# A change to a kernel

A Trainium2 kernel in Tile for eight cores. Each change is traced through the code before it is run; then its result is given, and at the end why.

## The inputs

From the reference program:

~~~python
D_MODEL = 1024
BATCH = 1
SEQ = 128
DEPTH = 1
DEC_BATCH = 1
DEC_SEQ = 512
PAST_LEN = 128
GRID_W = 64
FFT_GROUPS = 4
FFT_GC = 128
FFT_W = FFT_GROUPS * FFT_GC
SGU_GROUPS = 4
SGU_GC = 128
SGU_W = SGU_GROUPS * SGU_GC
SGU_CHUNK = 128
GLA_H = 4
GLA_DK = 128
GLA_DV = 256
GLA_LR = 16
GLA_GATE_NORM = 16.0
GLA_CHUNK = 64
D_FF = 2816
N_BRANCH = 3
N_ADA = 6
LN_EPS = 1e-5
SPLITS = [FFT_W, SGU_W, SGU_W, GLA_H * GLA_DK, GLA_H * GLA_DK, GLA_H * GLA_DV, GLA_H * GLA_DV, 2 * GLA_LR, N_BRANCH * D_MODEL]
D_IN = sum(SPLITS)
kernel_name = "hybrid_fourier_sgu_gla_diffusion_step"
_first_inputs = setup_float32
_narrow_inputs = setup_float32
~~~

The reference program's inputs, by name, type and shape, before any split over the cores:

~~~text
x_prompt: bfloat16 [1, 128, 1024]
x_sample: bfloat16 [1, 512, 1024]
state_gla: bfloat16 [1, 1, 2, 4, 128, 256]
c: bfloat16 [1, 1024]
c_ctx: bfloat16 [1024]
w_in: bfloat16 [1, 1024, 7712]
b_merge: bfloat16 [1, 3, 1024]
w_fft_out: bfloat16 [1, 512, 1024]
sgu_g: bfloat16 [1, 512]
sgu_ws: bfloat16 [1, 4, 128, 128]
sgu_b: bfloat16 [1, 4, 128]
w_sgu_out: bfloat16 [1, 512, 1024]
gla_w2: bfloat16 [1, 2, 16, 512]
gla_b: bfloat16 [1, 2, 512]
gla_norm_g: bfloat16 [1, 256]
w_gla_out: bfloat16 [1, 1024, 1024]
w_o: bfloat16 [1, 1024, 1024]
ln1_g: bfloat16 [1, 1024]
ln1_b: bfloat16 [1, 1024]
w_ada: bfloat16 [1, 1024, 6144]
b_ada: bfloat16 [1, 6144]
w_up: bfloat16 [1, 1024, 5632]
w_dw: bfloat16 [1, 3, 3, 2816]
b_dw: bfloat16 [1, 2816]
w_down: bfloat16 [1, 2816, 1024]
ln2_g: bfloat16 [1, 1024]
ln2_b: bfloat16 [1, 1024]
~~~

## The kernel

This version passes the check below. Parts that the changes do not touch are left out, as marked.

~~~python
import numpy as np
import concourse.bass as bass
from concourse import mybir
from concourse.libnrt import PhysicalAddress, get_dma_mask_from_physical, logical_to_physical_core_id
ALL = ("core_a", "core_b", "hbm")
PAIR = ("core_a", "core_b")
G8 = [list(range(8))]
BF = mybir.dt.bfloat16
F32 = mybir.dt.float32
A = mybir.AluOpType
ACT = mybir.ActivationFunctionType
EPS = 1e-5
ALPHA = 2.0 ** 0.25
I32 = mybir.dt.int32
def input_shard_spec():
    return {
        "x_prompt": (None, ALL, None),
        "x_sample": (None, ALL, None),
        "c": (None, ALL),
        "c_ctx": (ALL,),
        "w_ada": (None, ALL, None),
        "sgu_ws": (None, PAIR, None, None),
# ... lines 23 to 33 left out
def _consts(b16):
# ... lines 35 to 45 left out
    cc[0, 5] = 1.0
    hi = np.float32(b16(ALPHA))
    cc[:, 6] = np.eye(128) * hi
    cc[:, 7] = np.eye(128) * (ALPHA - hi)
    c = np.arange(128)
    ang = 2 * np.pi * np.outer(c, c) / 128
# ... lines 52 to 56 left out
    a5 = 2 * np.pi * (np.outer(t, t) % 512) / 512
    dft = np.zeros((128, 2, 4, 512), np.float32)
    dft[:, 0] = (np.cos(a5) / np.sqrt(512)).reshape(4, 128, 512).transpose(1, 0, 2)
    dft[:, 1] = (-np.sin(a5) / np.sqrt(512)).reshape(4, 128, 512).transpose(1, 0, 2)
    dfp = np.zeros((128, 2, 128), np.float32)
    dfp[:, 0] = np.cos(ang) / np.sqrt(128)
# ... lines 63 to 69 left out
    for k in range(16):
        oh[k, k, :] = 1.0
    return cc, cs, dft, dfp, rsel, oh
def kernel(tc, ins, outs):
    nc = tc.nc
# ... lines 75 to 77 left out
    def pin(r):
        prev = last.get(r.ins.engine)
        if prev is not None:
            tc.add_manual_dep(
                r.ins, prev, mybir.DependencyInfo(mybir.DependencyClass.NoSync, mybir.DependencyReason.DATA), reason="program order")
        last[r.ins.engine] = r.ins.name
        return r
    class Ordered:
        def __init__(self, eng):
            self.eng = eng
        def __getattr__(self, name):
            f = getattr(self.eng, name)
            def call(*a, **k):
                return pin(f(*a, **k))
            return call
    v_, s_, g_, t_ = [Ordered(e) for e in (nc.vector, nc.scalar, nc.gpsimd, nc.tensor)]
    cc_np, cs_np, dft_np, dfp_np, rsel_np, oh_np = _consts(b16)
    cc_d = nc.inline_tensor(cc_np.astype(b16), name="c_misc")
    cs_d = nc.inline_tensor(cs_np.astype(b16), name="c_cs")
    dft_d = nc.inline_tensor(dft_np.astype(b16), name="c_dft")
    dfp_d = nc.inline_tensor(dfp_np.astype(b16), name="c_dfp")
    rsel_d = nc.inline_tensor(rsel_np.astype(b16), name="c_rsel")
    oh_d = nc.inline_tensor(oh_np.astype(b16), name="c_oh")
    xp = ins["x_prompt"]
    xs = ins["x_sample"]
    w_in = ins["w_in"]
    w_ada = ins["w_ada"]
    with tc.sbuf_pool(name="sb", bufs=1) as sb, tc.psum_pool(name="ps", bufs=1) as ps:
        share = dict(
            xnr="R10b", xT0="ocs", xn0="R2f", ocr="R10b", yr="R10b", hT="R10c", part="R10c",
            rmr1="R8a", dft="R8a", dg="R8a", afr="R5c", h2r0="R5c", ubr="R5d", h2r1="R5d",
            eP0="E0", gel0="E0", eP1="E1", gel1="E1", eN0="E2", gel2="E2", eN1="E3", act0="E3", qT="E4", act1="E4", kT="E5", act2="E5", sm0="sm0", tr="E8", nrm="nrm", ors="E8", rc="E9", mT="E9", fT="E6", afs="E6", o2="E7", ubs="E7",
            w_g0="R2h", w_os0="R2h", w_g1="R2i", w_os1="R2i", w_r="R2j", gb10="R2j", w_f="R2k", gb11="R2k",
            ada1="R4a", ap_="R4a",
            W0="R5a", x1="R5a", W1="R5b", cacc="R5b",
            w_q="R2a", rmr2="R2a", xn2="R2a", w_k="R2b", yo="R2b", m1="R2c", rg="R2d", m2="R2d", accb="R2d",
            sp="R2e", m3="R2e", xs1="R2f",
        )
        def T(shape, dt, name):
            return sb.tile(shape, dt, name=name, tag=share.get(name, name))
        def big(name):
            return ps.tile([128, 1024], F32, tag="big", bufs=2, name=name)
        def sm(name, dt=F32):
            return ps.tile([128, 512] if dt == F32 else [128, 1024], dt, tag="sm", bufs=4, name=name)
        def act(out, in_, func, **k):
            return s_.activation(out, in_, func, **k)
        flight = []
        def ld(dst, src, after=None, limit=3.0):
            r = pin(nc.sync.dma_start(out=dst, in_=src))
            n = dst.dtype_size() if hasattr(dst, "dtype_size") else 2
            row = dst.shape[-1] * n
            tot = n
            for e in dst.shape:
                tot *= e
            est = tot / (330.0 if row >= 512 else 180.0) / 1000.0
            dep, ahead = None, 0.0
            for prev, e in reversed(flight):
# ... lines 135 to 138 left out
            for d in (dep, after):
                if d is not None:
                    tc.add_manual_dep(
                        r.ins, d.ins.name,
                        mybir.DependencyInfo(mybir.DependencyClass.Sync, mybir.DependencyReason.DATA), reason="load order")
            flight.append((r, est))
            return r
        def wcols(dst, w, col, n, k0=0, k1=8, **k):
            ld(dst, w[0, 128 * k0:128 * k1, bass.ds(col, n)].rearrange("(k p) c -> p k c", p=128), **k)
        eps_t = T([128, 1], F32, "eps_t")
        v_.memset(eps_t[:], EPS)
# ... lines 150 to 157 left out
        def first(eng, dst, src):
            pin(eng.dma_start(out=dst, in_=src))
        first(nc.sync, xo[0:64, :], xs[0, :, :])
        first(nc.scalar, xo[64:80, :], xp[0, :, :])
        first(nc.sync, cT[:, 0:1], ins["c"][0, :].rearrange("(p o) -> p o", o=1))
        first(nc.scalar, cT[:, 1:2], ins["c_ctx"][:].rearrange("(p o) -> p o", o=1))
        first(nc.scalar, ident, cc_d[:, 0, :])
        for h in range(2):
# ... lines 166 to 170 left out
        half = pid % 2
        first(nc.scalar, brow[:], ins["b_ada"][0, :].rearrange("(q p) -> q p", p=128))
        w_ulr = T([128, 8, 96], BF, "w_ulr")
        ld(w_ulr[:, :, 64:96], w_in[0, :, 4608:4640].rearrange("(k p) c -> p k c", p=128))
        wcols(w_ulr[:, :, 0:64], w_in, pid * 64 + 512, 64)
        w2t = T([128, 256], BF, "w2t")
        g_.memset(w2t[64:128, :], 0.0)
        vrow = T([4, 128], BF, "vrow")
        CT = (128, 128, 96)
        one_t = T([128, 1], BF, "one_t")
        v_.memset(one_t[:], 1.0)
        def rsqrt_act(dst, var):
            act(dst, var, ACT.Abs_reciprocal_sqrt, bias=eps_t[0:var.shape[0], :])
        def rsqrt_pool(dst, src, pre=1.0):
            v_.tensor_scalar(dst, src, pre, EPS, A.mult, A.add)
            g_.tensor_tensor(dst, dst, mhalf[0:dst.shape[0], 0:dst.shape[1]], A.pow)
        def wide(name, use_big=False):
            if use_big:
                return [(big(name), 0, 640)]
            return [(sm(name + "a"), 0, 512), (sm(name + "b"), 512, 640)]
        def part_of(p, a, b):
            for t, c0, c1 in p:
                if c0 <= a and b <= c1:
                    return t[:, a - c0:b - c0]
            raise AssertionError
        def each(p, f):
            for t, c0, c1 in p:
                f(t[:, 0:c1 - c0], slice(c0, c1))
        def send(col, d, s, sem, **kw):
            inc = col.remote_dma_broadcast_einops(d, s, remote_sem=sem, **kw)
            pin(col.last_trigger)
            return inc
        def exchange(pairs, stream=None, **kw):
            with tc.collective(replica_groups=G8, shared_outs=[d for d, _ in pairs], sems=len(pairs), stream=stream) as col:
                for (d, s), sem in zip(pairs, col.sems):
                    inc = send(col, d, s, sem, **kw)
                    col.wait_inc(sem, inc, acquire=[d])
        def moments(t, name):
            st = T([80, 2, 6], F32, "st_" + name)
            mv = T([80, 2], F32, "mv_" + name)
            for h in range(2):
                v_.bn_stats(st[:, h, :], t[h])
            v_.bn_aggr(mv[:], st[:].rearrange("p a b -> p (a b)"))
            return mv
        mv0 = moments([xo[:, 0:512], xo[:, 512:1024]], "0")
        rs0 = T([80, 1], F32, "rs_0")
# ... lines 217 to 223 left out
        def mods_mm(adat, nq, name):
            pm = sm("pm_" + name)
            for q in range(nq):
                t_.matmul(pm[:, 2 * q:2 * q + 2], lhsT=adat[:, 128 * q:128 * q + 128], rhs=csl[:], start=True, stop=True)
            mo = T([128, nq, 2], F32, "mo_" + name)
            v_.tensor_copy(mo[:], pm[:, 0:2 * nq].rearrange("p (q c) -> p q c", c=2))
            rmr = T([128, 8, nq, 2], F32, "rmr" + name)
            return mo, rmr
        def mods_sum(rmr, nq, boff, name):
            red = T([128, nq, 2], F32, "rd" + name)
            v_.tensor_reduce(red[:], rmr[:].rearrange("p r q c -> p q c r"), mybir.AxisListType.X, A.add)
            v_.tensor_tensor(red[:], red[:], bT[:, boff:boff + nq].unsqueeze(2).to_broadcast([128, nq, 2]), A.add)
            return red
# ... lines 237 to 240 left out
        mo1, rmr1 = mods_mm(ada1, 16, "1")
# ... lines 242 to 265 left out
        w_vv = T([128, 8, 192], BF, "w_vv")
# ... lines 267 to 291 left out
        dft = T([128, 2, 4, 512], BF, "dft")
        ld(dft[:, 0], dft_d[:, 0, :, :])
        ld(dft[:, 1], dft_d[:, 1, :, :])
        ada2 = T([128, 4096], BF, "ada2")
# ... lines 296 to 312 left out
        sc1 = rm1[:, 8:16, :]
        def pmm(p, w, n, k0, k1):
            for k in range(k0, k1):
                for a, b in ((0, 512), (512, 640)):
                    t_.matmul(part_of(p, a, b)[0:n, :], lhsT=w[:, k, :], rhs=hT[:, k, a:b], start=(k == 0), stop=(k == 7))
        def proj(name, w, n=128, use_big=False):
            p = wide(name, use_big)
            pmm(p, w, n, 0, 8)
            return p
        def busy(n, rhs=None):
            pw_ = sm("pw_")
            for _ in range(n):
                t_.matmul(pw_[:, 0:512], lhsT=ident, rhs=cst[:, 0:4, :].rearrange("p a b -> p (a b)") if rhs is None else rhs, start=True, stop=True)
# ... lines 326 to 345 left out
        def vproj(b, mid=None):
            p_v = sm("p_v%d" % b)
            n = 2 if b < 2 else 1
            for i in range(2 * b, 2 * b + n):
                for k in range(8):
                    t_.matmul(p_v[:, 192 * (i % 2):192 * (i % 2) + 192], lhsT=hT[:, k, 128 * i:128 * i + 128], rhs=w_vv[:, k, :], start=(k == 0), stop=(k == 7))
                if mid is not None and i == 2 * b:
                    mid()
            v_.tensor_copy(vvg[:, 2 * b:2 * b + n, :], p_v[:, 0:192 * n].rearrange("p (t f) -> p t f", f=192))
# ... lines 355 to 381 left out
        def ktrans(d):
            pk = sm("pkt", BF)
            for i in range(5):
                t_.transpose(pk[:, 128 * i:128 * i + 128], kg[d][:, 128 * i:128 * i + 128], ident)
            kt_ = T([128, 5, 128], BF, "kgt%d" % d)
            v_.tensor_copy(kt_[:], pk[:, 0:640].rearrange("p (i c) -> p i c", i=5))
            kgt.append(kt_)
# ... lines 389 to 398 left out
        def qgate(d):
            qg.append(T([128, 640], BF, "qg%d" % d))
            v_.tensor_mul(qg[d][:], qT[:], eP[d][:])
        S = [T([128, 10, 128], BF, "S%d" % d) for d in range(2)]
        W = [T([128, 10, 128], F32, "W%d" % d) for d in range(2)]
# ... lines 404 to 422 left out
        def state(d, c, pc):
            if d == 0:
                act(S[d][:, c, :], W[d][:, pc, :], ACT.Copy, scale=dec[d][:, pc:pc + 1])
            else:
                g_.tensor_scalar(S[d][:, c, :], W[d][:, pc, :], dec[d][:, pc:pc + 1], 0.0, A.mult, A.add)
        def scan(n):
            for d in range(2):
                c = n if d == 0 else 7 - n
                o = 512 * (c % 2) + 128 * (c // 2)
                u = pU[d][:, o:o + 128]
                if n == 0:
                    v_.tensor_tensor(W[d][:, c, :], u, s0[:, d, :], A.add)
                else:
                    pc = c - 1 if d == 0 else c + 1
                    state(d, c, pc)
                    v_.scalar_tensor_tensor(W[d][:, c, :], W[d][:, pc, :], dec[d][:, pc:pc + 1], u, A.mult, A.add)
        def intra(d):
            pA = wide("pA%d" % d)
            for i in range(5):
                sl = slice(128 * i, 128 * i + 128)
                t_.matmul(part_of(pA, 128 * i, 128 * i + 128), lhsT=kg[d][:, sl], rhs=qg[d][:, sl], start=True, stop=True)
            return pA
        def mask(d, pA):
            a_ = T([128, 640], BF, "am%d" % d)
            each(pA, lambda p, sl: v_.tensor_tensor(
                a_[:, sl].rearrange("p (i c) -> p i c", c=128), p.rearrange("p (i c) -> p i c", c=128),
                cst[:, 3 + d, :].unsqueeze(1).to_broadcast([128, (sl.stop - sl.start) // 128, 128]), A.mult))
            am.append(a_)
        tg = []
        def gate(n, p_g=None, k0=0):
            p_g = wide("p_g%d" % n) if p_g is None else p_g
            pmm(p_g, w_g[n], 128, k0, 8)
            t = T([128, 640], BF, "tg%d" % n)
            each(p_g, lambda p, sl: act(t[:, sl], p, ACT.Tanh, scale=0.5, bias=vecT[:, n:n + 1]))
            tg.append(t)
# ... lines 458 to 488 left out
        wdT = T([128, 3, 10], F32, "wdT")
        pw = sm("pw", BF)
        t_.transpose(pw[:, 0:128], wsg[:], ident)
        for ct in range(3):
            t_.transpose(pw[0:CT[ct], 128 + 16 * ct:128 + 16 * ct + 10], wdr[:, 128 * ct:128 * ct + CT[ct]], ident[0:10, 0:10])
        t_.transpose(pw[:, 192:196], vrow[:], ident[0:4, 0:4])
        v_.tensor_scalar_mul(vecT[:], pw[:, 192:196], 0.5)
        mo2, rmr2 = mods_mm(ada2, 32, "2")
        exchange([(rmr2[:], mo2[:])], repeat="R p q c -> S p R q c")
        v_.scalar_tensor_tensor(rg[:], tr[:], 1.0, rc[:], A.add, A.mult)
        p_p = wide("p_p")
        for i in range(5):
            t_.matmul(part_of(p_p, 128 * i, 128 * i + 128), lhsT=fT[:, 128 * i:128 * i + 128], rhs=cst2[:], start=True, stop=True)
        fp = T([128, 5, 128], BF, "fp")
        each(p_p, lambda p, sl: act(fp[:, sl.start // 128:sl.stop // 128, :], p.rearrange("p (i c) -> p i c", c=128), ACT.Copy))
        act(wsT[:], pw[:, 0:128], ACT.Copy)
        for ct in range(3):
            act(wdT[0:CT[ct], ct, :], pw[0:CT[ct], 128 + 16 * ct:128 + 16 * ct + 10], ACT.Copy)
        p_o = big("p_o")
        for i in range(5):
            sl = slice(128 * i, 128 * i + 128)
            mm = [(vv[:, i, :], am[0][:, sl], sl), (vv[:, i, :], am[1][:, sl], sl)]
            for c in (2 * i, 2 * i + 1):
                cl = slice(64 * c, 64 * c + 64)
                for d in range(2):
                    first = (c == (0 if d == 0 else 7)) if c < 8 else (c == (8 if d == 0 else 9))
                    if first and c >= 8:
                        continue
                    lt = s0[:, d, :] if first else S[d][:, c, :]
                    mm.append((lt, qg[d][:, cl], cl))
            for n, (lt, rh, osl) in enumerate(mm):
                t_.matmul(p_o[:, osl], lhsT=lt, rhs=rh, start=(n == 0), stop=(n == len(mm) - 1), skip_group_check=True)
        ocs = T([128, 640], BF, "ocs")
        CUT = ((0, 384), (384, 640))
        for c0, c1 in CUT:
            v_.scalar_tensor_tensor(ocs[:, c0:c1], p_o[:, c0:c1], vecT[:, 3:4], rg[:, c0:c1], A.mult, A.mult)
        o2 = T([128, 640], BF, "o2")
        act(o2[:], p_o[:, 0:640], ACT.Square)
        ocr = T([128, 8, 640], BF, "ocr")
        exchange([(ocr[:, :, c0:c1], ocs[:, c0:c1]) for c0, c1 in CUT], "o", repeat="R (p m) f -> S (R p) m f", sizes=dict(m=8))
        p_a = wide("p_a")
        for i in range(4):
            for e in range(2):
                t_.matmul(part_of(p_a, 0, 512)[0:64], lhsT=fp[:, i, 64 * e:64 * e + 64], rhs=dft[:, e, i, :], start=(i == 0 and e == 0), stop=(i == 3 and e == 1))
        for e in range(2):
            t_.matmul(part_of(p_a, 512, 640)[0:64], lhsT=fp[:, 4, 64 * e:64 * e + 64], rhs=dfp[:, e, :], start=(e == 0), stop=(e == 1))
        p_s = sm("p_s")
        for i in range(5):
            t_.matmul(p_s[:, i:i + 1], lhsT=o2[:, 128 * i:128 * i + 128], rhs=one_t[:], start=True, stop=True)
# ... lines 538 to 544 left out
        afs = T([64, 640], BF, "afs")
        each(p_a, lambda p, sl: act(afs[:, sl], p[0:64], ACT.Copy))
        sss = T([128, 5], F32, "sss")
        v_.tensor_copy(sss[:], p_s[:, 0:5])
        ssr = T([128, 8, 5], F32, "ssr")
        exchange([(ssr[:], sss[:])], "s", repeat="R p f -> S p R f")
        afr = T([128, 4, 640], BF, "afr")
        exchange([(afr[:], afs[:])], "a", repeat="R (p m) f -> S (R p) m f", sizes=dict(m=4))
        def rowgate(n, c, gr):
            pb = big("pb%d%d" % (n, c))
            for k in range(8):
                t_.matmul(pb[:, 128 * k:128 * k + 128], lhsT=oh[:, 8 * c + k, :], rhs=gr[:], start=True, stop=True)
            return pb
        def rowgate_c(n, off):
            gc = T([128, 2, 8], BF, "gc%d" % n)
            v_.tensor_copy(gc[:], rm2[:, off:off + 8, :].rearrange("p k c -> p c k"))
            return gc
        def rowgate_t(gcs):
            pg = sm("pgT", BF)
            for n, gc in enumerate(gcs):
                t_.transpose(pg[0:16, 128 * n:128 * n + 128], gc[:].rearrange("p c k -> p (c k)"), ident)
            return [pg[0:16, 128 * n:128 * n + 128] for n in range(len(gcs))]
        def rowgate_r(n, pg, mul):
            gr = T([16, 128], BF, "gr%d" % n)
            v_.tensor_scalar_mul(gr[:], pg, mul)
            return gr
        rm2 = mods_sum(rmr2, 32, 16, "2")
        gc1, gc2 = rowgate_c(0, 0), rowgate_c(1, 24)
        for i in range(5):
            v_.tensor_scalar(vg[:, i, :], vg[:, i, :], vmv[:, i, 0:1], vrs[:, i:i + 1], A.subtract, A.mult)
        gate(0)
        act(uT[:], ul[0:64, :], ACT.Gelu_apprx_tanh)
        vn = T([128, 5, 64], BF, "vn")
        v_.tensor_tensor(vn[:], vg[:], sgg[:].unsqueeze(1).to_broadcast([128, 5, 64]), A.mult)
        pg1, pg2 = rowgate_t([gc1, gc2])
        gr1, gr2 = rowgate_r(0, pg1, 0.5), rowgate_r(1, pg2, 1.0)
        p_m = big("p_m")
        for i in range(5):
            sl = slice(128 * i, 128 * i + 128)
            t_.matmul(p_m[0:64, sl], lhsT=vn[:, i, :], rhs=wsT[:], start=(i % 4 == 0), stop=False, skip_group_check=True)
        for i, n in ((0, 4), (4, 1)):
            t_.matmul(
                p_m[0:64, 128 * i:128 * i + 128 * n], lhsT=cst[0:1, 5, 0:64], rhs=sgb[0:1, :].unsqueeze(1).to_broadcast([1, n, 128]),
                start=False, stop=True, skip_group_check=True)
        s4 = T([128, 4, 5], F32, "s4")
        rst = T([128, 4, 5], F32, "rst")
        ss4 = ssr[:].rearrange("p (h s) i -> p h s i", s=2)
        v_.tensor_tensor(s4[:], ss4[:, :, 0, :], ss4[:, :, 1, :], A.add)
        rsqrt_pool(rst[:].rearrange("p h i -> p (h i)"), s4[:].rearrange("p h i -> p (h i)"), 1.0 / 256)
        ubs = T([64, 640], BF, "ubs")
        u_sent = v_.tensor_tensor(ubs[:], p_m[0:64, 0:640], uT[:], A.mult)
        ubr = T([128, 4, 640], BF, "ubr")
        exchange([(ubr[:], ubs[:])], "v", repeat="R (p m) f -> S (R p) m f", sizes=dict(m=4))
        for d in range(2):
            b = 9 if d == 0 else 8
            g_.tensor_scalar(fin[:, d, :], W[d][:, b, :], dec[d][:, b:b + 1], 0.0, A.mult, A.add)
        lnv = {}
        for nm in ("ln1_g", "ln1_b", "ln2_g", "ln2_b"):
            lnv[nm] = T([80, 1024], BF, nm)
            ld(lnv[nm][:], ins[nm][0:1, :].to_broadcast([80, 1024]), after=u_sent)
        w_ua = T([128, 8, 352], BF, "w_ua")
        w_ug = T([128, 8, 352], BF, "w_ug")
        for w, off in ((w_ua, 0), (w_ug, 2816)):
            for h in range(2):
                wcols(w[:, 4 * h:4 * h + 4, :], ins["w_up"], pid * 352 + off, 352, 4 * h, 4 * h + 4)
        w_dn = T([128, 3, 1024], BF, "w_dn")
        for ct in range(3):
            ld(w_dn[0:CT[ct], ct, :], ins["w_down"][0, 128 * ct:128 * ct + CT[ct], :])
        def yout(name, w, src, nk, cuts, use_big=False):
            p = wide(name, use_big)
            for a, b in cuts:
                for j in range(nk):
                    t_.matmul(part_of(p, a, b), lhsT=w[:, j, :], rhs=src[:, j, a:b], start=(j == 0), stop=(j == nk - 1))
            return p
        def owned(f, t, a, b):
            if a >= 512:
                f(t[:, a:b], slice(a, b), lambda x: x)
            else:
                f(t[:, 0:512].rearrange("p (i s j) -> p s i j", i=4, s=8)[:, a // 64:b // 64], slice(a, b), lambda x: x.rearrange("p (s i j) -> p s i j", i=4, j=16))
        m1 = T([128, 640], BF, "m1")
        m2 = T([128, 640], BF, "m2")
# ... lines 626 to 629 left out
        v_.tensor_copy(
            rsb[:].rearrange("p i (h q) -> p h i q", h=4),
            rst[:].unsqueeze(3).to_broadcast([128, 4, 5, 32]))
        w_os = [T([128, 1024], BF, "w_os%d" % c) for c in range(2)]
        def out_rows(c):
            v_.tensor_mul(w_os[c][:], w_o[:], rowgate(0, c, gr1)[:, :])
        out_rows(0)
        p_g = wide("p_g2")
        pmm(p_g, w_g[2], 128, 0, 4)
        p_b = big("p_b")
        for i in range(5):
            t_.matmul(p_b[:, 128 * i:128 * i + 128], lhsT=rsb[:, i, :], rhs=ident, start=True, stop=True)
        ors = T([128, 640], BF, "ors")
        act(ors[:], p_b[:, 0:640], ACT.Copy)
        def rescale(n):
            c0, c1 = CUT[n]
            for eng, m0, m1_ in ((g_, 6, 8), (v_, 0, 6)):
                o = ocr[:, m0:m1_, c0:c1]
                eng.tensor_tensor(o, o, ors[:, c0:c1].unsqueeze(1).to_broadcast([128, m1_ - m0, c1 - c0]), A.mult)
        rescale(0)
        rescale(1)
        gate(2, p_g, 4)
        out_rows(1)
        ya = yout("ya", w_fo, afr, 4, ((0, 512), (512, 640)))
        each(ya, lambda p, sl: v_.scalar_tensor_tensor(m1[:, sl], tg[0][:, sl], 1.0, p, A.add, A.mult))
        yb = yout("yb", w_so, ubr, 4, ((0, 512), (512, 640)))
        each(yb, lambda p, sl: v_.scalar_tensor_tensor(m2[:, sl], tg[1][:, sl], 1.0, p, A.add, A.mult))
        v_.tensor_tensor(m1[:], m1[:], m2[:], A.add)
        def base(p, x):
            for h in range(2):
                t_.matmul(p[h][0:80, :], lhsT=ident[0:80, 0:80], rhs=x[:, 512 * h:512 * h + 512], start=True, stop=False)
            return p
        for a, b in ((0, 384), (384, 512), (512, 640)):
            yc = (big if a == 0 else sm)("yc%d" % a)
            for j in range(8):
                t_.matmul(yc[:, 0:b - a], lhsT=w_go[:, j, :], rhs=ocr[:, j, a:b], start=(j == 0), stop=(j == 7))
            v_.scalar_tensor_tensor(m3[:, a:b], tg[2][:, a:b], 1.0, yc[:, 0:b - a], A.add, A.mult)
            owned(lambda d, sl, o: v_.tensor_tensor(d, o(m3[:, sl]), o(m1[:, sl]), A.add), mT, a, b)
            if a == 384:
                p_x = base([sm("p_x0"), sm("p_x1")], xo)
        x1s = T([80, 1024], BF, "xs1")
        pds = {}
        def start(nm, g, hs, new, partial):
            for h in hs:
                t = new("pd_%s%d%d" % (nm, g[0], h))
                for n, i in enumerate(g):
                    pds[i, h] = t[:, 512 * n:512 * n + 512]
            for h in hs:
                for i in g:
                    partial(pds[i, h], i, h, 0)
        def rscatter(nm, stream, p, steps, partial, middle):
            part = T([128, 5, 1024], BF, "part")
            rsv = T([128, 5, 1024], BF, "rsv")
            with tc.collective(replica_groups=G8, shared_outs=[rsv[:]], sems=5, stream=stream) as col:
                for g, hs, new in steps:
                    if new is not None:
                        start(nm, g, hs, new, partial)
                        continue
                    for i in g:
                        for h in range(2):
                            partial(pds[i, h], i, h, 1)
                    for i in g:
                        v_.tensor_copy(part[:, i, 0:512], pds[i, 0])
                        act(part[:, i, 512:1024], pds[i, 1], ACT.Copy)
                        inc = send(col, rsv[:, i, :], part[:, i, :], col.sems[i], rearrange="R (S j) n -> S (R j) n", sizes=dict(j=16))
                        col.wait_inc(col.sems[i], inc, acquire=[rsv[:, i, :]])
            p = middle(p)
            for i in range(5):
                for h in range(2):
                    t_.matmul(p[h][0:80, :], lhsT=rsel[:, i, :], rhs=rsv[:, i, 512 * h:512 * h + 512], start=False, stop=(i == 4))
            return [t[0:80, :] for t in p]
        def partial1(p, i, h, part):
            if part == 0:
                t_.matmul(p, lhsT=mT[:, 128 * i:128 * i + 128], rhs=w_os[i // 4][:, 512 * h:512 * h + 512], start=True, stop=True)
        sc2 = T([128, 8, 2], F32, "sc2")
        yr = T([128, 5, 1024], BF, "yr")
        def middle1(p):
            v_.tensor_scalar_add(sc2[:], rm2[:, 16:24, :], 1.0)
            for i in range(5):
                v_.memset(yr[:, i, :], 0.0)
            busy(3)
            return p
        B2 = (0, 1)
        p_x = rscatter("p_x", "r", p_x, (
            ((0,), B2, sm), ((1, 2), B2, big), ((0,), B2, None), ((3,), B2, sm), ((1, 2), B2, None),
            ((4,), B2, big), ((3,), B2, None), ((4,), B2, None)), partial1, middle1)
        PT = ((3, 4, 5), (1, 3, 4, 5), (3, 4, 5))
        dg = T([128, 3, 9, 128], BF, "dg")
        for ct in range(3):
            n = CT[ct]
            for tp in PT[ct]:
                g_.tensor_scalar(dg[0:n, ct, tp, 0:n], ident[0:n, 0:n], wdT[0:n, ct, tp:tp + 1], 0.0, A.mult, A.add)
        ap_ = T([128, 3, 10, 66], BF, "ap_")
        pp_ = T([128, 3, 130], BF, "pp_")
        g_.memset(ap_[:], 0.0)
        g_.memset(pp_[:], 0.0)
        class Affine:
            def __init__(self, p, gname, bname, name, out):
                self.p, self.g, self.b, self.name, self.out = p, lnv[gname], lnv[bname], name, out
                self.mv = moments(p, name)
                self.nrm = T([80, 1024], BF, "nrm")
                self.nm = T([80, 1], F32, "nm_" + name)
                self.rs = T([80, 1], F32, "rs_" + name)
                self.nb = T([80, 1], F32, "nb_" + name)
                rsqrt_act(self.rs[:], self.mv[:, 1:2])
            def neg(self):
                v_.tensor_scalar_mul(self.nm[:], self.mv[:, 0:1], -1.0)
                act(self.nb[:], self.nm[:], ACT.Copy, scale=self.rs[:])
                act(self.nrm[:, 512:1024], self.p[1], ACT.Identity, scale=self.rs[:], bias=self.nb[:])
            def one(self, c, n):
                sl = slice(c, c + n)
                v_.scalar_tensor_tensor(self.nrm[:, sl], self.p[0][:, sl], self.mv[:, 0:1], self.g[:, sl], A.subtract, A.mult)
            def two(self, c, n):
                sl = slice(c, c + n)
                v_.scalar_tensor_tensor(self.out[:, sl], self.nrm[:, sl], self.rs[:], self.b[:, sl], A.mult, A.add)
            def mul(self, c, n):
                sl = slice(c, c + n)
                v_.tensor_tensor(self.nrm[:, sl], self.nrm[:, sl], self.g[:, sl], A.mult)
            def add(self, c, n):
                sl = slice(c, c + n)
                v_.tensor_tensor(self.out[:, sl], self.nrm[:, sl], self.b[:, sl], A.add)
        x1 = T([80, 1024], BF, "x1")
        f1 = Affine(p_x, "ln1_g", "ln1_b", "a", x1)
        f1.neg()
        f1.one(0, 512)
        f1.two(0, 512)
        f1.mul(512, 512)
        st2 = T([80, 2, 6], F32, "st_b")
        v_.bn_stats(st2[:, 0, :], x1[:, 0:512])
        f1.add(512, 512)
        v_.bn_stats(st2[:, 1, :], x1[:, 512:1024])
        mv2 = T([80, 2], F32, "mv_b")
        rs2 = T([80, 1], F32, "rs_b")
        v_.bn_aggr(mv2[:], st2[:].rearrange("p a b -> p (a b)"))
        gb2 = []
        for c in range(2):
            gb2.append(T([128, 1024], BF, "gb1%d" % c))
            act(gb2[c][:], rowgate(1, c, gr2)[:, :], ACT.Copy)
        rsqrt_act(rs2[:], mv2[:, 1:2])
        act(x1s[:], x1[:], ACT.Copy, scale=ALPHA)
        xn2 = T([80, 1024], BF, "xn2")
        for h in range(2):
            sl = slice(512 * h, 512 * h + 512)
            v_.tensor_scalar(xn2[:, sl], x1[:, sl], mv2[:, 0:1], rs2[:], A.subtract, A.mult)
        h2 = [T([128, 4, 80], BF, "h2%d" % h) for h in range(2)]
        h2r = [T([128, 8, 4, 80], BF, "h2r%d" % h) for h in range(2)]
        with tc.collective(replica_groups=G8, shared_outs=[h2r[0][:], h2r[1][:]], sems=2) as col:
            for h in range(2):
                pt2 = sm("pt2", BF)
                for k in range(4):
                    t_.transpose(pt2[:, 80 * k:80 * k + 80], xn2[:, 512 * h + 128 * k:512 * h + 128 * k + 128], ident[0:80, 0:80])
                pv = pt2[:, 0:320].rearrange("p (k t) -> p k t", k=4)
                tok = ((0, slice(0, 64)), (1, slice(64, 80)))
                th = T([128, 4, 80], BF, "th%d" % h)
                for c, sl in tok:
                    v_.tensor_tensor(th[:, :, sl], pv[:, :, sl], sc2[:, 4 * h:4 * h + 4, c].unsqueeze(2).to_broadcast([128, 4, sl.stop - sl.start]), A.mult)
                for c, sl in tok:
                    v_.tensor_tensor(h2[h][:, :, sl], th[:, :, sl], rm2[:, 8 + 4 * h:12 + 4 * h, c].unsqueeze(2).to_broadcast([128, 4, sl.stop - sl.start]), A.add)
                inc = send(col, h2r[h][:], h2[h][:], col.sems[h], repeat="R p k f -> S p R k f")
                col.wait_inc(col.sems[h], inc, acquire=[h2r[h][:]])
        def up(p, w, ct, k0, k1):
            n = CT[ct]
            for k in range(k0, k1):
                lt = w[:, k, 128 * ct:128 * ct + n]
                r = h2r[k // 4][:, :, k % 4, :]
                for a, b, t0, t1 in ((0, 512, 0, 64), (512, 640, 64, 80)):
                    t_.matmul(part_of(p, a, b)[0:n, :], lhsT=lt, rhs=r[:, :, t0:t1], start=(k == 0), stop=(k == 7))
        fir = T([128, 2, 8, 128], BF, "fir")
        exchange([(fir[:], fin[:])], "s", repeat="R p d v -> S p d R v")
        for d in range(2):
            nc.sync.dma_start(
                out=outs[2][0, 0, d, :, :, :].rearrange("h k v -> k h v"),
                in_=fir[:, d, :, :].rearrange("p (h s) v -> p h (s v)", s=2))
        busy(7)
        w_ds = [w_dn, T([128, 3, 1024], BF, "w_ds1")]
        for c in (1, 0):
            for q in range(3):
                g_.tensor_tensor(w_ds[c][0:CT[q], q, :], w_dn[0:CT[q], q, :], gb2[c][0:CT[q], :], A.mult)
        actv, gel = [], []
        cacc = T([128, 2, 512], F32, "cacc")
        accb = T([128, 2, 512], BF, "accb")
        p_ua, p_ug = {}, {}
        def padded(ct):
            n = CT[ct]
            act(ap_[0:n, ct, 1:9, 1:65], part_of(p_ua[ct], 0, 512)[0:n].rearrange("p (r c) -> p r c", r=8), ACT.Copy)
            act(pp_[0:n, ct, 1:129], part_of(p_ua[ct], 512, 640)[0:n], ACT.Copy)
        def shifted(ct, tp):
            dy, dx = tp // 3, tp % 3
            return ap_[0:CT[ct], ct, dy:dy + 8, dx:dx + 64]
        def taps(ct, middle=None):
            n = CT[ct]
            todo = [tp for tp in range(9) if tp not in PT[ct]]
            acc = cacc[0:n, ct % 2, :].rearrange("p (r c) -> p r c", r=8)
            for q, tp in enumerate(todo):
                w = wdT[0:n, ct, tp:tp + 1]
                if q == 0:
                    v_.tensor_scalar_mul(acc, shifted(ct, tp), w)
                else:
                    d = acc if q < len(todo) - 1 else accb[0:n, ct % 2, :].rearrange("p (r c) -> p r c", r=8)
                    v_.scalar_tensor_tensor(d, shifted(ct, tp), w, acc, A.mult, A.add)
                if q == 2 and middle is not None:
                    middle()
        def conv(ct, between=None):
            n = CT[ct]
            p_c = wide("p_c%d" % ct)
            for q, tp in enumerate(PT[ct]):
                t_.matmul(part_of(p_c, 0, 512)[0:n, :], lhsT=dg[0:n, ct, tp, 0:n], rhs=shifted(ct, tp), start=(q == 0), stop=False)
            for dx in range(3):
                t_.matmul(part_of(p_c, 512, 640)[0:n, :], lhsT=dg[0:n, ct, 3 + dx, 0:n], rhs=pp_[0:n, ct, dx:dx + 128], start=(dx == 0), stop=(dx == 2))
            if between is not None:
                between()
            t_.matmul(part_of(p_c, 0, 512)[0:n, :], lhsT=ident[0:n, 0:n], rhs=accb[0:n, ct % 2, :], start=False, stop=True)
            gel.append(T([128, 640], BF, "gel%d" % ct))
            actv.append(T([128, 640], BF, "act%d" % ct))
            each(p_c, lambda p, sl: act(gel[ct][0:n, sl], p[0:n, :], ACT.Gelu_apprx_tanh, bias=wdT[0:n, ct, 9:10]))
        def glu(ct):
            n = CT[ct]
            for a, b in ((0, 512), (512, 640)):
                owned(lambda d, sl, o: v_.tensor_tensor(d, o(gel[ct][0:n, sl]), o(part_of(p_ug[ct], a, b)[0:n]), A.mult), actv[ct][0:n, :], a, b)
        p_ua[0], p_ug[0], p_ua[1] = wide("p_ua0"), wide("p_ug0", True), wide("p_ua1")
        up(p_ua[0], w_ua, 0, 0, 4)
        up(p_ug[0], w_ug, 0, 0, 4)
        up(p_ua[1], w_ua, 1, 0, 2)
        up(p_ua[0], w_ua, 0, 4, 8)
        padded(0)
        taps(0)
        up(p_ug[0], w_ug, 0, 4, 8)
        up(p_ua[1], w_ua, 1, 2, 8)
        padded(1)
        p_ug[1] = wide("p_ug1", True)
        up(p_ug[1], w_ug, 1, 0, 8)
        conv(0)
        taps(1, lambda: glu(0))
        p_ua[2] = wide("p_ua2")
        up(p_ua[2], w_ua, 2, 0, 8)
        padded(2)
        conv(1)
        taps(2, lambda: glu(1))
        p_ug[2] = wide("p_ug2", True)
        up(p_ug[2], w_ug, 2, 0, 8)
        def partial2(p, i, h, part):
            sl = slice(512 * h, 512 * h + 512)
            for ct in ((0, 1), (2,))[part]:
                n = CT[ct]
                t_.matmul(p, lhsT=actv[ct][0:n, 128 * i:128 * i + 128], rhs=w_ds[i // 4][0:n, ct, sl], start=(ct == 0), stop=(ct == 2))
        conv(2, lambda: start("p_y", (0,), B2, sm, partial2))
        glu(2)
        act(warm[:], eps_t[:], ACT.Abs_reciprocal_sqrt)
        p_y = rscatter("p_y", "r", None, (
            ((1, 2), (0,), big), ((3,), B2, sm), ((0,), B2, None), ((1, 2), (1,), big), ((1, 2), B2, None),
            ((4,), B2, sm), ((3,), B2, None), ((4,), B2, None)), partial2, lambda p: base([sm("p_y0"), sm("p_y1")], x1s))
        yo = T([80, 1024], BF, "yo")
        f2 = Affine(p_y, "ln2_g", "ln2_b", "c", yo)
        f2.one(0, 256)
        f2.neg()
        f2.two(0, 256)
        f2.one(256, 256)
        f2.two(256, 256)
        f2.mul(512, 256)
        f2.mul(768, 256)
        f2.add(512, 256)
        f2.add(768, 256)
        with tc.collective(replica_groups=G8, shared_outs=[yr[:]], sems=4) as col:
            for arm in tc.SwitchCoreId([mybir.EngineType.Pool], n=128):
                r = arm.logical % 8
# ... lines 895 to 898 left out
                for h in range(4):
                    c = slice(256 * h, 256 * h + 256)
                    for d, sl in ((yr[64 * (r % 2):64 * (r % 2) + 64, r // 2, c], slice(0, 64)), (yr[16 * r:16 * r + 16, 4, c], slice(64, 80))):
                        col.remote_dma(d, yo[sl, c], remote_sem=col.sems[h], pid=pa.pnc, routing_id=pa.rid, dma_engine_mask=mask_of[r])
                if r == 0:
                    for h in range(4):
                        col.wait_inc(col.sems[h], 2 * sum(bin(m).count("1") for m in mask_of), acquire=[yr[:, :, 256 * h:256 * h + 256]])
        for h in range(4):
            c = slice(256 * h, 256 * h + 256)
            (nc.scalar if h % 2 else nc.sync).dma_start(out=outs[1][0, :, c].rearrange("(i p) d -> p i d", p=128), in_=yr[:, 0:4, c])
            (nc.sync if h % 2 else nc.scalar).dma_start(out=outs[0][0, :, c], in_=yr[:, 4, c])
~~~

## The check

Each version is built for the chip and then run in the instruction-level simulator with its race detector on. The run must end, and the outputs must be finite and agree with the reference within bounds. A version can fail by a data race, a semaphore race, a deadlock, NaN or inf, wrong values, a read of memory that it has not written, or a refusal by the build. The simulator fills memory that was never written with NaN and refuses most reads of bytes that still belong to an earlier tile. Tile gives a tile its slot at its first write; tiles of one tag take their slots in the order in which the code first writes them, while other ready work may be reordered; a deadlock over slots is found when the kernel is built. The race detector takes semaphore waits and drains, with what follows from them, as order. Queue order serves between TensorE's matmuls and transposes, except in the row-tile case below; on another engine it does not order a compute instruction's write after an earlier compute instruction's read, whatever the distance. It also counts as data races, when nothing orders them, two engines on one PSUM bank and 32-partition quadrant, reads included; two matmuls from different row tiles of one tiling mode into one bank and quadrant; and two Pool instructions in which different Q7 cores both read or both write the same 16 partitions, the cores being counted from each operand's start partition. A wait on an engine's compute instruction covers its earlier compute instructions. Most reads of SBUF or PSUM bytes last written under another tensor's name are refused, padding included.

## Change 1, to the kernel above

~~~diff
--- before.py
+++ after.py
@@ -105,7 +105,7 @@
     with tc.sbuf_pool(name="sb", bufs=1) as sb, tc.psum_pool(name="ps", bufs=1) as ps:
         share = dict(
             xnr="R10b", xT0="ocs", xn0="R2f", ocr="R10b", yr="R10b", hT="R10c", part="R10c",
-            rmr1="R8a", dft="R8a", dg="R8a", afr="R5c", h2r0="R5c", ubr="R5d", h2r1="R5d",
+            w_uas="ada2", w_ugs0="w_vv", w_ugs1="S0", h2pr="R2h", rmr1="R8a", dft="R8a", dg="R8a", afr="R5c", h2r0="R5c", ubr="R5d", h2r1="R5d",
             eP0="E0", gel0="E0", eP1="E1", gel1="E1", eN0="E2", gel2="E2", eN1="E3", act0="E3", qT="E4", act1="E4", kT="E5", act2="E5", sm0="sm0", tr="E8", nrm="nrm", ors="E8", rc="E9", mT="E9", fT="E6", afs="E6", o2="E7", ubs="E7",
             w_g0="R2h", w_os0="R2h", w_g1="R2i", w_os1="R2i", w_r="R2j", gb10="R2j", w_f="R2k", gb11="R2k",
             ada1="R4a", ap_="R4a",
@@ -595,6 +595,10 @@
         u_sent = v_.tensor_tensor(ubs[:], p_m[0:64, 0:640], uT[:], A.mult)
         ubr = T([128, 4, 640], BF, "ubr")
         exchange([(ubr[:], ubs[:])], "v", repeat="R (p m) f -> S (R p) m f", sizes=dict(m=4))
+        sc2 = T([128, 8, 2], F32, "sc2")
+        v_.tensor_scalar_add(sc2[:], rm2[:, 16:24, :], 1.0)
+        shb = T([128, 8], BF, "shb")
+        v_.tensor_copy(shb[:], rm2[:, 8:16, 0])
         for d in range(2):
             b = 9 if d == 0 else 8
             g_.tensor_scalar(fin[:, d, :], W[d][:, b, :], dec[d][:, b:b + 1], 0.0, A.mult, A.add)
@@ -650,6 +654,12 @@
         rescale(1)
         gate(2, p_g, 4)
         out_rows(1)
+        w_uas = T([128, 8, 352], BF, "w_uas")
+        w_ugs = [T([128, 4, 352], BF, "w_ugs%d" % h) for h in range(2)]
+        def scaled(g, k):
+            return w_ugs[k // 4][:, k % 4, :] if g else w_uas[:, k, :]
+        for k in range(8):
+            act(scaled(0, k), w_ua[:, k, :], ACT.Copy, scale=sc2[:, k, 0:1])
         ya = yout("ya", w_fo, afr, 4, ((0, 512), (512, 640)))
         each(ya, lambda p, sl: v_.scalar_tensor_tensor(m1[:, sl], tg[0][:, sl], 1.0, p, A.add, A.mult))
         yb = yout("yb", w_so, ubr, 4, ((0, 512), (512, 640)))
@@ -693,6 +703,7 @@
                         act(part[:, i, 512:1024], pds[i, 1], ACT.Copy)
                         inc = send(col, rsv[:, i, :], part[:, i, :], col.sems[i], rearrange="R (S j) n -> S (R j) n", sizes=dict(j=16))
                         col.wait_inc(col.sems[i], inc, acquire=[rsv[:, i, :]])
+                tc.hold_ready_signals(G8, col.last_trigger.ins)
             p = middle(p)
             for i in range(5):
                 for h in range(2):
@@ -701,12 +712,10 @@
         def partial1(p, i, h, part):
             if part == 0:
                 t_.matmul(p, lhsT=mT[:, 128 * i:128 * i + 128], rhs=w_os[i // 4][:, 512 * h:512 * h + 512], start=True, stop=True)
-        sc2 = T([128, 8, 2], F32, "sc2")
         yr = T([128, 5, 1024], BF, "yr")
         def middle1(p):
-            v_.tensor_scalar_add(sc2[:], rm2[:, 16:24, :], 1.0)
-            for i in range(5):
-                v_.memset(yr[:, i, :], 0.0)
+            for k in range(8):
+                v_.tensor_scalar_mul(scaled(1, k), w_ug[:, k, :], sc2[:, k, 0:1])
             busy(3)
             return p
         B2 = (0, 1)
@@ -765,35 +774,56 @@
         for c in range(2):
             gb2.append(T([128, 1024], BF, "gb1%d" % c))
             act(gb2[c][:], rowgate(1, c, gr2)[:, :], ACT.Copy)
+        p_h = sm("p_h")
+        for ct in range(3):
+            for g, w in enumerate((w_ua, w_ug)):
+                for k in range(8):
+                    t_.matmul(
+                        p_h[0:CT[ct], 2 * ct + g:2 * ct + g + 1], lhsT=w[:, k, 128 * ct:128 * ct + CT[ct]], rhs=shb[:, k:k + 1],
+                        start=(k == 0), stop=(k == 7))
+        shift = T([128, 6], F32, "shift")
+        act(shift[:, 0:4], p_h[:, 0:4], ACT.Copy)
+        act(shift[0:96, 4:6], p_h[0:96, 4:6], ACT.Copy)
         rsqrt_act(rs2[:], mv2[:, 1:2])
-        act(x1s[:], x1[:], ACT.Copy, scale=ALPHA)
         xn2 = T([80, 1024], BF, "xn2")
         for h in range(2):
             sl = slice(512 * h, 512 * h + 512)
             v_.tensor_scalar(xn2[:, sl], x1[:, sl], mv2[:, 0:1], rs2[:], A.subtract, A.mult)
-        h2 = [T([128, 4, 80], BF, "h2%d" % h) for h in range(2)]
-        h2r = [T([128, 8, 4, 80], BF, "h2r%d" % h) for h in range(2)]
-        with tc.collective(replica_groups=G8, shared_outs=[h2r[0][:], h2r[1][:]], sems=2) as col:
+        h2 = [T([128, 4, 64], BF, "h2%d" % h) for h in range(2)]
+        h2r = [T([128, 8, 4, 64], BF, "h2r%d" % h) for h in range(2)]
+        thp = T([128, 8, 16], BF, "thp")
+        h2p = T([128, 8, 16], BF, "h2p")
+        h2pr = T([128, 8, 8, 16], BF, "h2pr")
+        with tc.collective(replica_groups=G8, shared_outs=[h2r[0][:], h2r[1][:], h2pr[:]], sems=3) as col:
+            pv = []
             for h in range(2):
                 pt2 = sm("pt2", BF)
                 for k in range(4):
                     t_.transpose(pt2[:, 80 * k:80 * k + 80], xn2[:, 512 * h + 128 * k:512 * h + 128 * k + 128], ident[0:80, 0:80])
-                pv = pt2[:, 0:320].rearrange("p (k t) -> p k t", k=4)
-                tok = ((0, slice(0, 64)), (1, slice(64, 80)))
-                th = T([128, 4, 80], BF, "th%d" % h)
-                for c, sl in tok:
-                    v_.tensor_tensor(th[:, :, sl], pv[:, :, sl], sc2[:, 4 * h:4 * h + 4, c].unsqueeze(2).to_broadcast([128, 4, sl.stop - sl.start]), A.mult)
-                for c, sl in tok:
-                    v_.tensor_tensor(h2[h][:, :, sl], th[:, :, sl], rm2[:, 8 + 4 * h:12 + 4 * h, c].unsqueeze(2).to_broadcast([128, 4, sl.stop - sl.start]), A.add)
-                inc = send(col, h2r[h][:], h2[h][:], col.sems[h], repeat="R p k f -> S p R k f")
-                col.wait_inc(col.sems[h], inc, acquire=[h2r[h][:]])
-        def up(p, w, ct, k0, k1):
+                pv.append(pt2[:, 0:320].rearrange("p (k t) -> p k t", k=4))
+            v_.tensor_copy(h2[0][:], pv[0][:, :, 0:64])
+            act(h2[1][:], pv[1][:, :, 0:64], ACT.Copy)
+            act(x1s[:], x1[:], ACT.Copy, scale=ALPHA)
+            for h in range(2):
+                v_.tensor_tensor(
+                    thp[:, 4 * h:4 * h + 4, :], pv[h][:, :, 64:80], sc2[:, 4 * h:4 * h + 4, 1].unsqueeze(2).to_broadcast([128, 4, 16]), A.mult)
+            v_.tensor_tensor(h2p[:], thp[:], rm2[:, 8:16, 1].unsqueeze(2).to_broadcast([128, 8, 16]), A.add)
+            for sem, d, x in zip(col.sems, (h2r[0], h2r[1], h2pr), (h2[0], h2[1], h2p)):
+                inc = send(col, d[:], x[:], sem, repeat="R p k f -> S p R k f")
+                col.wait_inc(sem, inc, acquire=[d[:]])
+            tc.hold_ready_signals(G8, col.last_trigger.ins, stream="s")
+        def up(p, g, ct, k0, k1):
             n = CT[ct]
             for k in range(k0, k1):
-                lt = w[:, k, 128 * ct:128 * ct + n]
-                r = h2r[k // 4][:, :, k % 4, :]
-                for a, b, t0, t1 in ((0, 512, 0, 64), (512, 640, 64, 80)):
-                    t_.matmul(part_of(p, a, b)[0:n, :], lhsT=lt, rhs=r[:, :, t0:t1], start=(k == 0), stop=(k == 7))
+                t_.matmul(
+                    part_of(p, 0, 512)[0:n, :], lhsT=scaled(g, k)[:, 128 * ct:128 * ct + n], rhs=h2r[k // 4][:, :, k % 4, :],
+                    start=(k == 0), stop=(k == 7))
+        def upp(p, g, ct):
+            n = CT[ct]
+            for k in range(8):
+                t_.matmul(
+                    part_of(p, 512, 640)[0:n, :], lhsT=(w_ua, w_ug)[g][:, k, 128 * ct:128 * ct + n], rhs=h2pr[:, :, k, :],
+                    start=(k == 0), stop=(k == 7))
         fir = T([128, 2, 8, 128], BF, "fir")
         exchange([(fir[:], fin[:])], "s", repeat="R p d v -> S p d R v")
         for d in range(2):
@@ -805,13 +835,15 @@
         for c in (1, 0):
             for q in range(3):
                 g_.tensor_tensor(w_ds[c][0:CT[q], q, :], w_dn[0:CT[q], q, :], gb2[c][0:CT[q], :], A.mult)
+        for i in range(5):
+            g_.memset(yr[:, i, :], 0.0)
         actv, gel = [], []
         cacc = T([128, 2, 512], F32, "cacc")
         accb = T([128, 2, 512], BF, "accb")
         p_ua, p_ug = {}, {}
         def padded(ct):
             n = CT[ct]
-            act(ap_[0:n, ct, 1:9, 1:65], part_of(p_ua[ct], 0, 512)[0:n].rearrange("p (r c) -> p r c", r=8), ACT.Copy)
+            act(ap_[0:n, ct, 1:9, 1:65], part_of(p_ua[ct], 0, 512)[0:n].rearrange("p (r c) -> p r c", r=8), ACT.Identity, bias=shift[0:n, 2 * ct:2 * ct + 1])
             act(pp_[0:n, ct, 1:129], part_of(p_ua[ct], 512, 640)[0:n], ACT.Copy)
         def shifted(ct, tp):
             dy, dx = tp // 3, tp % 3
@@ -844,34 +876,37 @@
             each(p_c, lambda p, sl: act(gel[ct][0:n, sl], p[0:n, :], ACT.Gelu_apprx_tanh, bias=wdT[0:n, ct, 9:10]))
         def glu(ct):
             n = CT[ct]
-            for a, b in ((0, 512), (512, 640)):
-                owned(lambda d, sl, o: v_.tensor_tensor(d, o(gel[ct][0:n, sl]), o(part_of(p_ug[ct], a, b)[0:n]), A.mult), actv[ct][0:n, :], a, b)
+            owned(lambda d, sl, o: v_.scalar_tensor_tensor(
+                d, o(part_of(p_ug[ct], 0, 512)[0:n]), shift[0:n, 2 * ct + 1:2 * ct + 2], o(gel[ct][0:n, sl]), A.add, A.mult), actv[ct][0:n, :], 0, 512)
+            owned(lambda d, sl, o: v_.tensor_tensor(
+                d, o(gel[ct][0:n, sl]), o(part_of(p_ug[ct], 512, 640)[0:n]), A.mult), actv[ct][0:n, :], 512, 640)
         p_ua[0], p_ug[0], p_ua[1] = wide("p_ua0"), wide("p_ug0", True), wide("p_ua1")
-        up(p_ua[0], w_ua, 0, 0, 4)
-        up(p_ug[0], w_ug, 0, 0, 4)
-        up(p_ua[1], w_ua, 1, 0, 2)
-        up(p_ua[0], w_ua, 0, 4, 8)
+        up(p_ua[0], 0, 0, 0, 4)
+        up(p_ug[0], 1, 0, 0, 4)
+        up(p_ua[1], 0, 1, 0, 2)
+        up(p_ua[0], 0, 0, 4, 8)
+        upp(p_ua[0], 0, 0)
         padded(0)
         taps(0)
-        up(p_ug[0], w_ug, 0, 4, 8)
-        up(p_ua[1], w_ua, 1, 2, 8)
+        up(p_ug[0], 1, 0, 4, 8)
+        upp(p_ug[0], 1, 0)
+        up(p_ua[1], 0, 1, 2, 8)
+        upp(p_ua[1], 0, 1)
         padded(1)
         p_ug[1] = wide("p_ug1", True)
-        up(p_ug[1], w_ug, 1, 0, 8)
+        up(p_ug[1], 1, 1, 0, 8)
+        upp(p_ug[1], 1, 1)
         conv(0)
         taps(1, lambda: glu(0))
         p_ua[2] = wide("p_ua2")
-        up(p_ua[2], w_ua, 2, 0, 8)
+        up(p_ua[2], 0, 2, 0, 8)
+        upp(p_ua[2], 0, 2)
         padded(2)
         conv(1)
         taps(2, lambda: glu(1))
         p_ug[2] = wide("p_ug2", True)
-        up(p_ug[2], w_ug, 2, 0, 8)
-        def partial2(p, i, h, part):
-            sl = slice(512 * h, 512 * h + 512)
-            for ct in ((0, 1), (2,))[part]:
-                n = CT[ct]
-                t_.matmul(p, lhsT=actv[ct][0:n, 128 * i:128 * i + 128], rhs=w_ds[i // 4][0:n, ct, sl], start=(ct == 0), stop=(ct == 2))
+        up(p_ug[2], 1, 2, 0, 8)
+        upp(p_ug[2], 1, 2)
         conv(2, lambda: start("p_y", (0,), B2, sm, partial2))
         glu(2)
         act(warm[:], eps_t[:], ACT.Abs_reciprocal_sqrt)
~~~

### Trace

1. Hunks in order.
- `share`: `w_uas` on `ada2`, `w_ugs0` on `w_vv`, `w_ugs1` on `S0`, `h2pr` on `R2h`.
- After exchange "v": `sc2` is moved up; `shb` [128, 8] bf16 is new.
- After `out_rows(1)`: tiles `w_uas`, `w_ugs`, helper `scaled`, eight ScalarE copies.
- `rscatter`: a `hold_ready_signals` call.
- `middle1`: the `sc2` add and the `yr` memsets go; eight VectorE scalings of `w_ug` come.
- LN2 region: `p_h`, `shift`, `h2`/`h2r` of 64 columns, `thp`, `h2p`, `h2pr`, three semaphores in place of two, new `up` and `upp`.
- `yr` memsets move to Pool after `w_ds`.
- `padded` takes a bias.
- `glu` is split into sample and prompt; calls of `up` get an index in place of a weight; `upp` calls are added; five lines `def partial2 ...` are removed.

2. Slot sizes. `ada2` has 4096 bf16 columns, 8192 bytes; `w_uas` needs 8*352*2 = 5632. `w_vv` has 8*192*2 = 3072; `w_ugs0` needs 4*352*2 = 2816. `S0` has 10*128*2 = 2560; `w_ugs1` needs 2816, so that slot grows by 256 bytes. `h2pr` needs 8*8*16*2 = 2048, equal to `w_os0` of 1024 bf16. The new `shb`, `shift`, `thp`, `h2p` need 16, 24, 256 and 256 bytes, while `th0` and `th1` (640 each) disappear and `h20`, `h21` shrink by 128 each. The sum does not grow.

3. Are the old tenants done? `ada2` is read by `mods_mm(ada2, 32, "2")`, before `w_uas` is written. `w_vv` is read in `vproj`, whose calls are in left-out lines, but `vvg` feeds `vg`, so they come before. `S[0]` is read last by the `p_o` matmuls, which come before `ocs`. `w_os[0]` is read by `partial1` for i = 0 to 3 in the first `rscatter`, ahead of the `h2pr` collective. In each case the release precedes the next tenant's first write in code order, so no slot cycle shows here.

4. `sc2` and `shb`. `rm2 = mods_sum(rmr2, 32, 16, "2")` is written before both. `sc2` is rm2[:, 16:24] + 1; `shb[:, k]` is the sample shift, column 0. The ScalarE copies take `scale=sc2[:, k, 0:1]`, a [128, 1] fp32 operand, which ScalarE accepts as a per-partition pointer. `w_ua` is loaded before. `scaled(0, k)` for k = 0, 3, 7 is w_uas[:, 0], [:, 3], [:, 7]. `scaled(1, 3)` is w_ugs[0][:, 3] and `scaled(1, 4)` is w_ugs[1][:, 0]. All eight planes of each weight are written before `up`.

5. `p_h`. For each (ct, g) eight matmuls of one column go to column 2*ct+g, starting at k = 0 and stopping at k = 7. Does a later start spoil an earlier group? The Trainium skill's PSUM page says that `first_mm` clears bits over the bank and quadrants, not data. Each group ends before the next starts, so columns 0 to 5 keep their sums. For ct = 2 only 96 rows are written, and `act(shift[0:96, 4:6], p_h[0:96, 4:6], ...)` reads just these. `shift[:, 0:4]` covers 128 rows of ct 0 and 1. Written bytes match read bytes.

6. The arithmetic. Sample: W^T((1+s)x + b) is (W scaled by rows)^T x + W^T b; `scaled` gives the first term, `shift` the second. `padded` adds column 2*ct inside the border only, so the border stays zero. `glu` adds column 2*ct+1 to `p_ug` and multiplies by `gel`; its one PSUM tensor input is legal on VectorE. The prompt keeps explicit modulation in `thp` and `h2p` with column 1 and unscaled weights in `upp`. This closes as algebra.

7. Shapes of the exchange. `h2r[h]` is [128, 8, 4, 64]; `h2r[k // 4][:, :, k % 4, :]` gives 8*64 = 512 columns. `h2pr[:, :, k, :]` gives 8*16 = 128 columns for `part_of(p, 512, 640)`. The semaphores are three for three sends, `zip(col.sems, ...)`, each with its own `wait_inc`. In the big tile of `p_ug`, columns 512 to 640 lie in another bank than 0 to 512, so `up` and `upp` do not clear each other's bits. In `p_ug[0]` the sample group pauses at k = 4 and its other half resumes in its own bank.

8. PSUM slots of tag `sm`, four in number. `p_h` is freed by the two `shift` copies. Two `pt2` tiles are now alive together until `thp` is formed. `p_x0` and `p_x1` are read out by `f1.neg()` and `f1.one` ahead of these. At most three of the four are needed then, so this closes.

9. `yr` on Pool. Its memsets precede the final collective with `shared_outs=[yr[:]]`, and `ocr`, the earlier tenant of `R10b`, was read by the `yc` matmuls long before. All five start at partition 0, so Q7 cores keep the same partitions. The `hold_ready_signals` calls follow a `send` in the same block, so `col.last_trigger` exists; its semantics are not printed.

10. The removed block. The deleted lines are `def partial2(p, i, h, part):`, `sl = slice(...)`, the `for ct` line, `n = CT[ct]` and the matmul. Who uses the name afterwards? The context line `conv(2, lambda: start("p_y", (0,), B2, sm, partial2))` stays, and the printed `p_y = rscatter("p_y", "r", None, (...), partial2, lambda p: ...)` is not touched. Is the definition moved to another hunk? The added lines of all hunks define `scaled`, `up` and `upp` only. The last hunk's header says 34 and 37 lines, and a count of its lines gives 34 old and 37 new, so nothing is missing from it. The offsets between hunks (0, 4, 10, 11, 9, 30, 32) also add up, so no further hunk holds it.

11. Could another definition be in left-out lines? The only definition in the printed passing code is the removed one, and left-out lines were part of that code, where a second copy would serve no purpose. So the lambda in `conv(2)` evaluates an unbound name: before the last p_c matmul of ct = 2, `between()` runs and Python raises NameError while the kernel is being traced. That is on every path, since `conv(2, ...)` is unconditional.

12. Weighing. The algebra, slots and semaphores of the new split closed; slot deadlocks or races would be found only after tracing. The missing `partial2` stops the trace itself, with certainty on every schedule and before any scheduling or simulation. The forecast is that the kernel cannot be built.

Verdict before the run: the build refuses it (chance of passing: 4 in 100).

### Result

The version was refused by the build.

~~~text
AssertionError: scalar_tensor_tensor: out lowers to [[640, 128], [16, 8], [128, 4], [1, 16]], which has 3 free dimensions of more than one element; the compiler back end takes at most two besides the partition dimension (contiguous dimensions merge: slice or rearrange the operand so that they do, or issue one scalar_tensor_tensor per outer index) (the compiler back end: "ScalarTensorTensor instruction requires 2D or 3D inputs")
~~~

## Trying a fix

The message rejects the output of a `scalar_tensor_tensor`: three free dimensions, [16, 8], [128, 4], [1, 16], where two are allowed. In `glu`, `owned(..., 0, 512)` views `actv[ct]` as "p s i j": s has step 16 and count 8, i step 128 and count 4, j step 1 and count 16. Nothing merges in that order. The removed `tensor_tensor` took this shape; the new `scalar_tensor_tensor` line set the fault off. One instruction per i can be issued: the output then is 8 runs of 16 with step 16, and both inputs step 64 and 1. That needs four instructions, against eight split over s. `glu(0)` is traced before `conv(2, ...)`, so the build had not yet reached the removed `partial2` of step 10, which both `start` and `rscatter` need; its definition is restored too.

~~~diff
--- before.py
+++ after.py
@@ -877,6 +877,10 @@
         def glu(ct):
             n = CT[ct]
-            owned(lambda d, sl, o: v_.scalar_tensor_tensor(
-                d, o(part_of(p_ug[ct], 0, 512)[0:n]), shift[0:n, 2 * ct + 1:2 * ct + 2], o(gel[ct][0:n, sl]), A.add, A.mult), actv[ct][0:n, :], 0, 512)
+            def sample(d, sl, o):
+                for i in range(4):
+                    v_.scalar_tensor_tensor(
+                        d[:, :, i, :], o(part_of(p_ug[ct], 0, 512)[0:n])[:, :, i, :], shift[0:n, 2 * ct + 1:2 * ct + 2],
+                        o(gel[ct][0:n, sl])[:, :, i, :], A.add, A.mult)
+            owned(sample, actv[ct][0:n, :], 0, 512)
             owned(lambda d, sl, o: v_.tensor_tensor(
                 d, o(gel[ct][0:n, sl]), o(part_of(p_ug[ct], 512, 640)[0:n]), A.mult), actv[ct][0:n, :], 512, 640)
@@ -908,4 +912,9 @@
         up(p_ug[2], 1, 2, 0, 8)
         upp(p_ug[2], 1, 2)
+        def partial2(p, i, h, part):
+            sl = slice(512 * h, 512 * h + 512)
+            for ct in ((0, 1), (2,))[part]:
+                n = CT[ct]
+                t_.matmul(p, lhsT=actv[ct][0:n, 128 * i:128 * i + 128], rhs=w_ds[i // 4][0:n, ct, sl], start=(ct == 0), stop=(ct == 2))
         conv(2, lambda: start("p_y", (0,), B2, sm, partial2))
         glu(2)
~~~

Each of the four instructions has at most two free dimensions in every operand, and together they write columns 0 to 511 exactly once with unchanged arithmetic. The restored definition gives `conv(2, ...)` and the second `rscatter` their function. No tile or slot is added. The remaining risk is a fault that the refusal hid, above all in the order set by the two `hold_ready_signals` calls or in the reused slots; the printed code shows none. Chance of passing: 77 in 100.

The patched version passed the check.

The pass confirms that the patched version builds and satisfies the simulator's checks; it was not run on a chip. The patch cures the fault for the check: the four calls compute the same 512 products, with no added order and no part of the change given up, at the price of three more VectorE instructions per ct. Both hunks were tested together, so the pass alone does not prove the need for the restored `partial2`.

## Why change 1 failed

The rule that decides the case comes from the build's message: a `scalar_tensor_tensor` operand may keep at most two free dimensions besides the partition once contiguous ones are merged. Before the change these lines used `tensor_tensor`, which the build accepted with the same view; the fused shift changed the instruction, not the layout. The second fault is Python's: `partial2` must be bound before the lambda in `conv(2, ...)` is called.

On a chip. The build refuses this version, so no program exists and nothing reaches a chip.

The trace in hindsight. The forecast of a build refusal came out, but by a wrong cause. The deciding steps, 10 and 11, found the missing `partial2`. That is a second fault in the printed code, but the build was refused earlier, and a NameError was not run. The patched version restores the definition.

Step 11 is false in "That is on every path": `glu(0)` stops the build before `conv(2)`. Step 12 is false in "The missing `partial2` stops the trace itself": the assertion does. Step 6 tested only the PSUM input of `glu` and did not count the free dimensions of `out`. Step 10 lists seven offsets for eight hunks; a second 0 is missing.

Step 3 rested on left-out `vproj` calls. The pass with the tags, semaphores and memsets kept supports steps 2 to 9 in the simulator, except for the form of `glu` in step 6, which the patch split into four instructions.

To carry over. When a `tensor_tensor` on a rearranged operand becomes `scalar_tensor_tensor`, write out the operand's step and count pairs, merge what is contiguous, and check that at most two free dimensions remain.
